# A change to a kernel

A Trainium2 kernel in raw Bass. Each change is traced through the code before it is run; then its result is given, and at the end why.

## The inputs

From the reference program:

~~~python
D_MODEL = 1024
BATCH = 1
SEQ = 256
DEPTH = 2
N_MIXERS = 2
N_META = 16
RWKV_HEAD = 64
RWKV_HEADS = D_MODEL // RWKV_HEAD
DECAY_LORA = max(32, int(round(1.8 * D_MODEL ** 0.5 / 32)) * 32)
AAA_LORA = max(32, int(round(1.8 * D_MODEL ** 0.5 / 32)) * 32)
GATE_LORA = max(32, int(round(0.6 * D_MODEL ** 0.8 / 32)) * 32)
GN_EPS = 64e-5
ATT_HEADS = 16
ATT_KV_HEADS = 4
ATT_HEAD_DIM = D_MODEL // ATT_HEADS
ATT_GROUP = ATT_HEADS // ATT_KV_HEADS
WINDOW = 128
ATT_BLOCK = 128
QKV_WIDTH = (ATT_HEADS + 2 * ATT_KV_HEADS) * ATT_HEAD_DIM
N_BUCKETS = 32
MAX_DISTANCE = 128
N_EXPERTS = 64
TOP_K = 8
N_GROUPS = 8
TOPK_GROUPS = 4
EXPERT_FF = 256
SHARED_FF = 256
ROUTED_SCALE = 2.5
MOE_BLOCK = 256
DEEPNORM_ALPHA = (2 * DEPTH) ** 0.25
DEEPNORM_BETA = (8 * DEPTH) ** -0.25
LN_EPS = 1e-5
N_RWKV_LAYERS = (DEPTH + 1) // 2
N_ATT_LAYERS = DEPTH // 2
kernel_name = 'hybrid_rwkv7_swa_sink_moe_deepnorm'
F32 = jnp.float32
~~~

The reference program's inputs, by name, type and shape:

~~~text
x: float32 [1, 256, 1024]
meta: float32 [16, 1024]
rel_bias: float32 [32, 16]
rwkv_mu: float32 [1, 6, 1024]
rwkv_w0: float32 [1, 1024]
rwkv_w1: float32 [1, 1024, 64]
rwkv_w2: float32 [1, 64, 1024]
rwkv_a0: float32 [1, 1024]
rwkv_a1: float32 [1, 1024, 64]
rwkv_a2: float32 [1, 64, 1024]
rwkv_g1: float32 [1, 1024, 160]
rwkv_g2: float32 [1, 160, 1024]
rwkv_k_k: float32 [1, 1024]
rwkv_k_a: float32 [1, 1024]
rwkv_r_k: float32 [1, 16, 64]
rwkv_w_r: float32 [1, 1024, 1024]
rwkv_w_k: float32 [1, 1024, 1024]
rwkv_w_v: float32 [1, 1024, 1024]
rwkv_w_o: float32 [1, 1024, 1024]
rwkv_lnx_g: float32 [1, 1024]
rwkv_lnx_b: float32 [1, 1024]
attn_w_qkv: float32 [1, 1024, 1536]
attn_b_qkv: float32 [1, 1536]
attn_sinks: float32 [1, 16]
attn_w_o: float32 [1, 1024, 1024]
attn_b_o: float32 [1, 1024]
ln_mix_g: float32 [2, 1024]
ln_mix_b: float32 [2, 1024]
ln_ffn_g: float32 [2, 1024]
ln_ffn_b: float32 [2, 1024]
moe_router: float32 [2, 1024, 64]
moe_bias: float32 [2, 64]
moe_w_gate: float32 [2, 64, 1024, 256]
moe_w_up: float32 [2, 64, 1024, 256]
moe_w_down: float32 [2, 64, 256, 1024]
shared_w_gate: float32 [2, 1024, 256]
shared_w_up: float32 [2, 1024, 256]
shared_w_down: float32 [2, 256, 1024]
~~~

## The kernel

This version passes the check below. Parts that the changes do not touch are left out, as marked.

~~~python
from contextlib import ExitStack
import numpy as np
import concourse.bass as bass
from concourse import mybir
ALU = mybir.AluOpType
ACT = mybir.ActivationFunctionType
AX = mybir.AxisListType
F32 = mybir.dt.float32
I32 = mybir.dt.int32
D = 1024
SEQ = 256
META = 16
T = SEQ + META
P = 128
KC = D // P
TILES = [(0, 128), (128, 128), (256, 16)]
NT = len(TILES)
HEADS = 16
# ... lines 19 to 24 stand in the diff
GLORA = 160
GN_EPS = 64e-5
LN_EPS = 1e-5
EXP_HALF = float(np.exp(-0.5))
ALPHA = float((2 * 2) ** 0.25)
# ... lines 30 to 35 left out
TOPK = 8
# ... lines 37 to 40 left out
SCALE = 2.5
SLOTS = 64
# ... lines 43 to 49 stand in the diff
SLOT = 2048
OUT_OF_RANGE = 65536.0
HIDDEN = -1.0e30
BIASLEN = 2 * T
class Steps:
    def __init__(self, sem, order):
        self.sem, self.first, self.units, n = sem, {}, dict(order), 0
        for name, units in order:
            self.first[name] = n
            n += units
        self.total, self.done = n, 0
    def index(self, name, u=0):
        assert 0 <= u < self.units[name], (name, u)
        return self.first[name] + u
    def at(self, name, u=None):
        return self.sem, self.index(name, self.units[name] - 1 if u is None else u) + 1
    def step(self, name, u=0):
        assert self.index(name, u) == self.done, (name, u, self.index(name, u), self.done)
        self.done += 1
        return self.sem, 1
    def end(self):
        return self.sem, self.total
# ... lines 72 to 82 left out
def hybrid_trunk(nc, I, out):
    with ExitStack() as ctx:
        def sb(name, shape, dt=F32):
            return ctx.enter_context(nc.sbuf_tensor(name, shape, dt))
        def sem(name):
            return ctx.enter_context(nc.semaphore(name))
        ps = ctx.enter_context(nc.psum_tensor("ps", [P, 8, 512], F32))
        ring = sb("ring", [P, RING, SLOT])
        h = sb("h", [P, NT, D])
        lnrow = sb("lnrow", [P, 2, D])
        router = sb("router", [P, 2, KC, E])
        rbias = sb("rbias", [P, 2, E])
        ident = sb("ident", [P, P])
# ... lines 96 to 104 stand in the diff
        up16d = sb("up16d", [P, P])
        low16 = sb("low16", [P, P])
        lowoff = sb("lowoff", [P, P])
        before = sb("before", [P, P])
        notfirst = sb("notfirst", [P, T])
        small = sb("small", [P, 256])
        eps = sb("eps", [P, 2])
# ... lines 112 to 125 left out
        hrows_d = [nc.dram_tensor(f"hrows{l}", (2 * T, D // 2), F32, kind="Internal").ap() for l in range(2)]
# ... lines 127 to 134 left out
        ln_loaded = sem("ln_loaded")
# ... lines 136 to 141 left out
        routed_loaded = [[sem(f"routed_loaded{t}_{j}") for j in range(TOPK // 2)] for t in range(NT - 1)]
        out_stored = sem("out_stored")
# ... lines 144 to 174 left out
        def rw_order(t, who):
# ... lines 176 to 186 left out
                o += {"pe": [(f"m_{t}", live), (f"kv_{t}", live)], "act": [(f"m_{t}", live)],
                      "dve": [(f"kv_{t}", live)]}[who]
# ... lines 189 to 213 stand in the diff
        moe_dve = [Steps(sem(f"route_dve{l}"),
                         [("zero", 2), ("hT", KC), ("choice", 1), ("top2", 24), ("gs", 1), ("rank", 15), ("keep", 1),
                          ("hide", 1), ("mask", 2), ("top8", 6), ("sel", 2), ("sm", 2), ("g0", 1), ("gsum", 1),
# ... lines 217 to 226 stand in the diff
        def heads_in(k):
# ... lines 228 to 233 left out
        for k in range(len(BATCHES)):
# ... lines 235 to 244 left out
            if k:
# ... lines 246 to 255 stand in the diff
        slot_count = [0] * (3 * SETS)
        slot_free = [None] * (3 * SETS)
        landed = {}
# ... lines 259 to 263 left out
        def slot3(s, k=KC):
            return ring[:, s, :].rearrange("p (k n) -> p k n", k=k)
# ... lines 266 to 294 left out
        plan("rwkv", "g2", s, [(ring[:, s, 0:1024], I["rwkv_g2"][0, 0:P]),
                               (ring[0:GLORA - P, s, 1024:2048], I["rwkv_g2"][0, P:GLORA])], rp.at("g"))
        m_slot, kv_slot = s, (n - 1) % RING
        slot_free[m_slot], slot_free[kv_slot] = rp.at(f"s_{NCH - 2}"), rv.at(f"sp_{NCH - 2}")
# ... lines 299 to 305 stand in the diff
                plan(f"moe{l}", f"sh{j}_{l}", 3 + j, [(ring[:, 3 + j, :], w[l].rearrange("(p k) n -> p (k n)", k=KC))],
                     moe_pe[l].at("sg"))
            plan(f"moe{l}", f"sh2_{l}", 5,
                 [(ring[:, 5, :], I["shared_w_down"][l].rearrange("(p j) n -> p (j n)", j=2))], moe_pe[l].at("sd"))
        class Main:
            onehot, values, index = sem("onehot_made"), sem("values_picked"), sem("index_ready")
# ... lines 312 to 353 left out
        A = [view(2176 * i, KC, T) for i in range(10)]
        kkn, cum = A[0], A[9]
        xx, zT = A[1], A[1]
        rT, kT, vT, wT, aT, gT = A[4], A[5], A[6], A[7], A[8], A[9]
        PEX, PIN, PMX = A[2], A[7], A[3]
        bT, bonus, yT = A[8], A[3], A[1]
# ... lines 360 to 364 left out
        UX = 21760 + 2048
# ... lines 366 to 373 left out
        S = [view(UX + 9 * 512 + 256 + 512 * i, PAIRS, HD) for i in range(2)]
# ... lines 375 to 379 left out
        facc = view(2 * 2176, NT, D)
# ... lines 381 to 389 left out
        few_o = [view(UX, D, rows=META), view(25440, D, rows=META)]
# ... lines 391 to 394 left out
        stat = small[:, 184:184 + 36].rearrange("p (t s) -> p t s", t=NT)
        mv = small[:, 220:226].rearrange("p (t s) -> p t s", t=NT)
        std = small[:, 226:229]
        rstd = small[:, 229:232]
# ... lines 399 to 410 left out
        def psum_of(steps, name, u=0):
            return ps[:, steps.index(name, u) % 8, :]
        def bank_free(eng, steps, evac, name, u=0):
# ... lines 414 to 416 left out
            for nm, first in steps.first.items():
                if first <= i < first + steps.units[nm]:
                    eng.wait_ge(*evac(nm, i - first))
        def r_evac(nm, u):
            base = nm.split("_")[0]
            if base == "ba" and not one_block(int(nm[-1])):
# ... lines 423 to 430 stand in the diff
                return rv.at("bonus", u)
            if nm == "mean":
                return rv.at("ym", u)
# ... lines 434 to 442 stand in the diff
                if nm == "lg":
# ... lines 444 to 476 left out
        macc = view(2176, NT, D)
# ... lines 478 to 516 left out
        rt = [view(17000, TOPK, D), view(5248, TOPK, D)]
        few = view(25192, D)
# ... lines 519 to 535 left out
        aacc = view(20750, NT, D)
# ... lines 537 to 885 left out
        def _(sp):
# ... lines 887 to 897 left out
            for l in range(2):
# ... lines 899 to 903 left out
                sp.dma_start(few, routed[l][(T - META) * TOPK:, :]).then_inc(few_loaded, 16)
                rv3 = routed[l].rearrange("(t k) d -> t k d", k=TOPK)
                for t in range(NT - 1):
                    for j in range(TOPK // 2):
                        sp.dma_start(rt[t][:, 2 * j:2 * j + 2, :], rv3[P * t:P * t + P, 2 * j:2 * j + 2, :])\
                            .then_inc(routed_loaded[t][j], 16)
# ... lines 910 to 921 stand in the diff
            nc.gpsimd.memset(ident[:, :], 0.0).then_inc(*consts.step("ones", 0))
            for m in (up16, up16d, up32, up32d, low16, lowoff, before, allones, headones):
                last = nc.gpsimd.memset(m[:, :], 1.0)
            nc.gpsimd.memset(headcol[:, :], 0.0)
# ... lines 926 to 935 left out
            def select(m, blk, op, base, cm, pattern, fill=0.0):
                v = m if blk is None else m.rearrange("p (b n) -> p b n", n=blk)
                nc.gpsimd.affine_select(out=v, in_=v, compare_op=op, fill=fill, base=base, pattern=pattern,
                                        channel_multiplier=cm).then_inc(made, 1)
                count[0] += 1
                pool.wait_ge(made, count[0])
# ... lines 942 to 956 left out
            select(lowoff[:, :], HALF, ALU.is_ge, -HALF, 1, [[-HALF, P // HALF], [0, HALF]])
            select(notfirst[:, 0:256], CHUNK, ALU.is_gt, 0, 0, [[0, 256 // CHUNK], [1, CHUNK]])
# ... lines 959 to 966 stand in the diff
            def load_ln(g, b):
                pool.dma_start(lnrow[:, 0, :], row(g)).then_inc(ln_loaded, 16)
                pool.dma_start(lnrow[:, 1, :], row(b)).then_inc(ln_loaded, 16)
            load_ln(I["ln_mix_g"][0], I["ln_mix_b"][0])
            pool.wait_ge(*rv.at("bias"))
# ... lines 972 to 1039 left out
        def _(pe):
            mm_ = nc.tensor.matmul
            def need(name):
                s, v, slot = landed[name]
                pe.wait_ge(s, v)
                return slot
# ... lines 1046 to 1048 left out
            def R(name, u=0):
                return start(rp, r_evac, name, u)
# ... lines 1051 to 1085 left out
            def head_sums(name, src, steps, ready):
                b = R(name)
# ... lines 1088 to 1101 stand in the diff
            for j in range(4):
                b = R("bias", j)
                mm_(b[0:HEADS, 0:T], relt[:, :], onehot[:, j // 2, T * (j % 2):T * (j % 2) + T], start=True,
                    stop=True).then_inc(*rp.step("bias", j))
# ... lines 1106 to 1155 left out
            for t, (r0, n) in enumerate(TILES):
# ... lines 1157 to 1245 left out
                for name, parts in (("m", 1), ("kv", 2)):
                    banks = [R(f"{name}_{t}", j) for j in range(len(live))]
                    for pr in range(PAIRS):
                        for part in range(parts):
                            for j, b in enumerate(banks):
                                rows = slice(CHUNK * j, CHUNK * j + CHUNK)
# ... lines 1252 to 1264 left out
            for c in range(C8):
                pe.wait_ge(*rv.at(f"y_{NCH - 1}"))
                b = R("mean", c)
                mm_(b[:, 0:T], headones[:, :], yT[:, c, :], start=True, stop=True).then_inc(*rp.step("mean", c))
# ... lines 1269 to 1292 stand in the diff
                for k in range(KC):
                    b = start(st, ev, "hT", k)
                    for t, (r0, n) in enumerate(TILES):
                        hv = h[0:n, t, :].rearrange("p (m k) -> p k m", k=KC)
                        m = nc.tensor.transpose(b[:, r0:r0 + n], hv[:, k, :], ident[0:n, 0:n])
                    m.then_inc(*st.step("hT", k))
# ... lines 1299 to 1321 left out
                for u in range(6):
                    r0, n = TILES[u // 2]
# ... lines 1324 to 1328 left out
                pe.wait_ge(*moe_dve[l].end())
                pe.wait_ge(*moe_act[l].end())
# ... lines 1331 to 1333 left out
                pe.wait_ge(few_loaded, 16 * (l + 1))
# ... lines 1335 to 1340 stand in the diff
                return start(ap, a_evac, name, u)
# ... lines 1342 to 1350 left out
            for t in range(NT - 1):
                r0, n = TILES[t]
# ... lines 1353 to 1389 left out
            def scores(k):
                t, g = BATCHES[k]
                r0, n = TILES[t]
# ... lines 1393 to 1497 left out
        def _(act):
            A_ = nc.scalar.activation
            def got(name, u=0, st=rp):
                act.wait_ge(*st.at(name, u))
                return psum_of(st, name, u)
# ... lines 1503 to 1518 left out
            for c in range(C8):
                b = got("k", c)[:, 0:T]
                nc.scalar.copy(kT[:, c, :], b)
                nc.scalar.activation(kkn[:, c, :], b, ACT.Copy, scale=param(PKK, c))
                A_(tmpN(c), b, ACT.Square, scale=param(PKK, c)).then_inc(*ra.step("k", c))
# ... lines 1524 to 1530 stand in the diff
                act.wait_ge(*rv.at("cumx", c))
                A_(PMX[:, c, :], PMX[:, c, :], ACT.Exp, scale=-EXP_HALF).then_inc(*ra.step("pm", c))
            for c in range(C8):
                A_(PIN[:, c, :], cum[:, c, :], ACT.Exp, scale=EXP_HALF).then_inc(*ra.step("pi", c))
            for c in range(C8):
                A_(PEX[:, c, :], cum[:, c, :], ACT.Exp, scale=-EXP_HALF).then_inc(*ra.step("pp", c))
# ... lines 1537 to 1547 left out
            for t, (r0, n) in enumerate(TILES):
# ... lines 1549 to 1564 left out
                for pair in range(pairs_of(t)):
                    both = (2 * pair, 2 * pair + 1)
# ... lines 1567 to 1593 left out
                    for g in both:
# ... lines 1595 to 1599 left out
                        nc.scalar.copy(bT[hr, prs, cols], by_pair).then_inc(*ra.step(nm))
# ... lines 1601 to 1620 stand in the diff
                for t, (r0, n) in enumerate(TILES):
                    nc.scalar.copy(stage[0:n, t, :].rearrange("p (k m) -> p k m", k=KC),
                                   h[0:n, t, :].rearrange("p (m k) -> p k m", k=KC)).then_inc(staged, 1)
                rows = hrows_d[l].rearrange("(t r) d -> t (r d)", r=2)
# ... lines 1625 to 1628 left out
                for t, (r0, n) in enumerate(TILES):
                    b = got("lg", t, moe_pe[l])
                    A_(score[0:n, t, :], b[0:n, 0:E], ACT.Sigmoid).then_inc(*sa.step("sc", t))
                for j in range(2):
                    b = got("sg", j, moe_pe[l])
                    A_(shid[:, j, :], b[:, 0:T], ACT.Silu).then_inc(*sa.step("sg", j))
                act.wait_ge(*moe_dve[l].end())
# ... lines 1636 to 1642 stand in the diff
            def bias_rows(dst, t, j, keys, plane, heads):
                first = TILES[t][0] - TILES[j][0] - TILES[j][1] + T + keys.start
                act.dma_start(dst, bass.AP(biasd.tensor, plane * BIASLEN + first,
                                           heads + [[1, keys.stop - keys.start]])).then_inc(bias_loaded, 16)
            real, meta = slice(0, P - META), slice(P - META, P)
            for par in range(2):
                heads = [[4 * BIASLEN, PAIRS], [1, META]]
                rows = hank[2][:, par, :]
# ... lines 1651 to 1690 left out
            for k, (t, g) in enumerate(BATCHES):
# ... lines 1692 to 1703 left out
                if t == 2:
                    nc.scalar.copy(turned_of(k)[0:META, 2, :, :], b[0:META, 0:256].rearrange("p (i m) -> p i m", i=2))\
                        .then_inc(*aa.step(f"pt{k}"))
                else:
                    nc.scalar.copy(turned_of(k)[:, t, :, :], b.rearrange("p (i m) -> p i m", i=4))\
                        .then_inc(*aa.step(f"pt{k}"))
# ... lines 1710 to 1726 stand in the diff
            V = nc.vector
            def got(name, u=0, st=rp):
                dve.wait_ge(*st.at(name, u))
                return psum_of(st, name, u)
# ... lines 1731 to 1736 stand in the diff
            def mixes(m):
# ... lines 1738 to 1754 left out
                V.tensor_copy(brow[:, j // 2, T * (j % 2):T * (j % 2) + T], got("bias", j)[0:HEADS, 0:T])\
# ... lines 1756 to 1777 left out
                                       op0=ALU.mult, op1=ALU.mult).then_inc(*rv.step("rk", c))
# ... lines 1779 to 1785 stand in the diff
            for c in range(C8):
                dve.wait_ge(*rv.at("b", c))
                V.scalar_tensor_tensor(out=zT[:, c, :], in0=kkn[:, c, :], scalar=-1.0, in1=PMX[:, c, :],
# ... lines 1789 to 1835 left out
            for t, (r0, n) in enumerate(TILES):
# ... lines 1837 to 1852 left out
                for pair in range(pairs_of(t)):
                    both = (2 * pair, 2 * pair + 1)
# ... lines 1855 to 1896 left out
                for j in range(len(live)):
                    V.tensor_copy(KVS[j], got(f"kv_{t}", j).rearrange("p (c m) -> p c m", c=PAIRS))\
# ... lines 1899 to 1961 stand in the diff
                def fin(ins, name, u=0):
                    ins.then_inc(*st.step(name, u))
                    dve.wait_ge(*st.at(name, u))
                V.memset(score, 0.0).then_inc(*st.step("zero", 0))
                V.memset(values, 0.0).then_inc(*st.step("zero", 1))
# ... lines 1967 to 2033 left out
                for u in range(6):
                    r0, n = TILES[u // 2]
                    cs = slice(512 * (u % 2), 512 * (u % 2) + 512)
# ... lines 2037 to 2043 left out
                es = end_dve[l]
                for half in range(2):
                    dve.wait_ge(*end_pe[l].at("few", half))
                    cs = slice(512 * half, 512 * half + 512)
# ... lines 2048 to 2060 stand in the diff
            for t in range(NT - 1):
                V.tensor_copy(hank[t][:, :, 0], sinks).then_inc(*av.step("sink", t))
# ... lines 2063 to 2100 left out
            for k, (t, g) in enumerate(BATCHES):
# ... lines 2102 to 2116 left out
                V.reciprocal(rden[k % 2][:, 0:heads_in(k)], dens[k % 2][:, 0:heads_in(k)]).then_inc(*av.step(f"den{k}"))
                if k:
                    normalised(k - 1)
# ... lines 2120 to 2155 stand in the diff
        'rwkv_g1', 'rwkv_g2', 'rwkv_k_k', 'rwkv_k_a', 'rwkv_r_k', 'rwkv_w_r', 'rwkv_w_k', 'rwkv_w_v', 'rwkv_w_o',
        'rwkv_lnx_g', 'rwkv_lnx_b', 'attn_w_qkv', 'attn_b_qkv', 'attn_sinks', 'attn_w_o', 'attn_b_o', 'ln_mix_g',
# ... lines 2158 to 2171 left out
    out = nc.dram_tensor("out_0", (1, SEQ, D), _mybir.dt.float32, kind="ExternalOutput").ap()
# ... lines 2173 to 2175 left out
~~~

## The check

Each version is built for the chip and then run in the instruction-level simulator with its race detector on. The run must end, and the outputs must be finite and agree with the reference within bounds. A version can fail by a data race, a semaphore race, a deadlock, NaN or inf, wrong values, a read of memory that it has not written, or a refusal by the build. The simulator fills memory that was never written with NaN and refuses most reads of bytes that still belong to an earlier tile. The race detector takes semaphore waits and drains, with what follows from them, as order. Queue order serves between TensorE's matmuls and transposes, except in the row-tile case below; on another engine it does not order a compute instruction's write after an earlier compute instruction's read, whatever the distance. It also counts as data races, when nothing orders them, two engines on one PSUM bank and 32-partition quadrant, reads included; two matmuls from different row tiles of one tiling mode into one bank and quadrant; and two Pool instructions in which different Q7 cores both read or both write the same 16 partitions, the cores being counted from each operand's start partition. A wait on an engine's compute instruction covers its earlier compute instructions. Most reads of SBUF or PSUM bytes last written under another tensor's name are refused, padding included.

## Change 1, to the kernel above

~~~diff
--- before.py
+++ after.py
@@ -19,6 +19,7 @@
 HD = 64
 PAIRS = HEADS // 2
 CHUNK = 32
+QUARTER = T // 4
 HALF = 16
 NCH = -(-T // CHUNK)
 LORA = 64
@@ -43,7 +44,6 @@
 UNROLL = 8
 HEAD = 5
 TAIL = 3
-LN_STEPS = 8
 ARENA = 30400
 SETS = 4
 RING = 6
@@ -96,9 +96,9 @@
         anti = sb("anti", [P, P])
         allones = sb("allones", [P, P])
         headones = sb("headones", [P, P])
-        headcol = sb("headcol", [P, 2 * (KC - 1) + HEADS])
-        headrow = sb("headrow", [HEADS, D])
-        headnorm = sb("headnorm", [HEADS, T])[:, :]
+        headcol = sb("headcol", [P, 2 * (KC - 1) + 2 * HEADS])
+        headrow = sb("headrow", [P, D])
+        headnorm = sb("headnorm", [P, QUARTER])[:, :]
         up16 = sb("up16", [P, P])
         up32 = sb("up32", [P, P])
         up32d = sb("up32d", [P, P])
@@ -189,25 +189,30 @@
             if t == NT - 1 and who != "act":
                 o += state_order(NCH - 1, who)
             return o
+        LN_TILE = (("st0", 1), ("st1", 1), ("mv", 1), ("sub", 1), ("rec", 1), ("out", 1))
+        def ln_steps(t, halves=True):
+            return [(f"{n}_{t}", u) for n, u in (((("res0", 1),) + LN_TILE[0:1] + (("res1", 1),) + LN_TILE[1:])
+                                                 if halves else (("res0", 1),) + LN_TILE)]
         C8 = KC
         rp = Steps(sem("rwkv_pe"), [("xT", C8), ("par", 1), ("wh", 1), ("k", C8), ("bias", 4), ("w", C8),
                                     ("ah", 1), ("n2s", 1), ("a", C8), ("r", C8), ("n2", C8), ("v", C8),
                                     ("bon", C8), ("gh", 2), ("g", C8)]
                    + per_tile(lambda t: rw_order(t, "pe"))
-                   + [("mean", C8), ("vars", 1), ("var", C8), ("o", 9)])
+                   + [("mean", C8), ("vars", 4), ("var", C8), ("o0", 2), ("fw", 1), ("o1_0", 1), ("o1_1", 1)])
         ra = Steps(sem("rwkv_act"), [("xT", C8), ("wh", 1), ("k", C8), ("w", C8), ("ah", 1), ("n2s", 1),
                                      ("a", C8), ("pm", C8), ("pi", C8), ("pp", C8), ("k2t", C8), ("r", C8),
                                      ("v", C8), ("gh", 2), ("g", C8)]
                    + per_tile(lambda t: rw_order(t, "act"))
-                   + [("ysq", C8), ("std", 1), ("few", 4), ("ln", 1)])
+                   + [("ysq", C8), ("std", 1), ("std0", 1), ("fw", 4), ("std2", 1), ("std1", 1)])
         rv = Steps(sem("rwkv_dve"), [("pad", 1)] + [s for c in range(C8) for s in ((f"xx{c}", 1), (f"mix1_{c}", 1))]
                    + [("par", 1), ("omk", 1), ("mix2", C8), ("mix4", C8), ("mix0", C8), ("bias", 4),
                       ("cum", C8), ("cumx", C8), ("mix3", C8), ("rnm", 1), ("rn", 1), ("k2", C8), ("rk", C8),
                       ("mix5", C8), ("kk", C8), ("b", C8), ("z", C8), ("pc", 2), ("bh", C8), ("rh", C8),
                       ("bonus", C8), ("s0", 1)]
                    + per_tile(lambda t: rw_order(t, "dve"))
-                   + [("ym", C8), ("yr", 1), ("yn", C8), ("yb", C8), ("yo", C8), ("res", 9),
-                      ("ln", LN_STEPS)])
+                   + [("ym", C8), ("yr", 1)]
+                   + [(f"{n}{c}", 1) for c in range(C8) for n in ("yn", "yb", "yo")]
+                   + ln_steps(0) + ln_steps(2, False) + ln_steps(1))
         moe_pe = [Steps(sem(f"route_pe{l}"), [("hT", KC), ("lg", NT), ("sg", 4), ("pos", 4), ("sd", 6)])
                   for l in range(2)]
         moe_act = [Steps(sem(f"route_act{l}"), [("sc", NT), ("sg", 2)]) for l in range(2)]
@@ -217,10 +222,14 @@
                           ("grec", 2), ("g1", 1),
                           ("g2", 1), ("kr", 3), ("kr2", 1), ("dest", 3), ("tok", 3), ("pos", 3), ("pos2", 1),
                           ("max", 1), ("maxi", 1), ("sd", 6)]) for l in range(2)]
-        end_act = [Steps(sem(f"combine_act{l}"), [("ln", 1)]) for l in range(2)]
-        end_pe = [Steps(sem(f"combine_pe{l}"), [("few", 2)]) for l in range(2)]
-        end_dve = [Steps(sem(f"combine_dve{l}"), [("few", 2), ("sum", TOPK * (NT - 1)), ("ln", LN_STEPS)])
-                   for l in range(2)]
+        ON_PE, ON_DVE_FIRST, ON_DVE_LAST = (0, 1, 3, 5), (2, 4), (6, 7)
+        NORM = ("st0", "st1", "mv", "sub", "rec", "out")
+        def norm_steps(t):
+            return [(f"{n}_{t}", 1) for n in NORM]
+        end_act = [Steps(sem(f"combine_act{l}"), [("std2", 1), ("std0", 1), ("std1", 1)]) for l in range(2)]
+        end_pe = [Steps(sem(f"combine_pe{l}"), [("few", 2), ("sum0", 2), ("sum1", 2)]) for l in range(2)]
+        end_dve = [Steps(sem(f"combine_dve{l}"), [("few", 2)] + norm_steps(2) + [("sum0", 6)] + norm_steps(0)
+                         + [("sum1", 6)] + norm_steps(1)) for l in range(2)]
         NK = [128, 256, 272]
         BATCHES = [(2, 0)] + [(t, g) for t in (1, 0) for g in range(KV)]
         LAST = len(BATCHES) - 1
@@ -246,10 +255,6 @@
                 ab_pe += [(f"pv{k - 1}", 1)]
                 ab_dve += [(f"nm{k - 1}", 1)]
         ab_pe += [("o1_0", 1), (f"pv{LAST}", 1), ("o1_1", 1), ("oT0", 2), ("fw", 1), ("o0_0", 1), ("o0_1", 1)]
-        LN_TILE = (("st0", 1), ("st1", 1), ("mv", 1), ("sub", 1), ("rec", 1), ("out", 1))
-        def ln_steps(t, halves=True):
-            return [(f"{n}_{t}", u) for n, u in (((("res0", 1),) + LN_TILE[0:1] + (("res1", 1),) + LN_TILE[1:])
-                                                 if halves else (("res0", 1),) + LN_TILE)]
         ab_act += [("oT0", 2), ("std1", 1), ("fw", 4), ("std2", 1), ("std0", 1)]
         ab_dve += [(f"nm{LAST}", 1)] + ln_steps(1) + ln_steps(2, False) + ln_steps(0)
         ap, aa, av = (Steps(sem("attn_pe"), ab_pe), Steps(sem("attn_act"), ab_act), Steps(sem("attn_dve"), ab_dve))
@@ -299,7 +304,7 @@
         n += 2
         for q in range(4):
             plan("rwkv", f"o{q}", n % RING, [(slot3(n % RING), w_nat(I["rwkv_w_o"][0], 256 * q, 256))],
-                 rp.at("o"))
+                 rp.at("o1_0" if q < 2 else "o1_1"))
             n += 1
         def plan_shared(l):
             for j, w in enumerate((I["shared_w_gate"], I["shared_w_up"])):
@@ -423,8 +428,6 @@
                 return rv.at(nm.replace("ba", "off"), u)
             if nm in rv.first and (nm not in ra.first):
                 return rv.at(nm, u)
-            if nm == "n2":
-                return rv.at("kk", u)
             if nm in ("xT", "r", "k", "v", "wh", "w", "ah", "a", "gh", "g", "n2s") or nm.startswith("tr"):
                 return ra.at(nm, u)
             if nm == "bon":
@@ -434,9 +437,15 @@
             if nm == "vars":
                 return ra.at("std")
             if nm == "var":
-                return rv.at("yn", u)
-            if nm == "o":
-                return rv.at("res", u)
+                return rv.at(f"yn{u | 3}")
+            if nm == "n2":
+                return rv.at("kk", u | 3)
+            if nm == "fw":
+                return ra.at("fw")
+            if nm == "o0":
+                return rv.at(f"res{u}_0")
+            if nm in ("o1_0", "o1_1"):
+                return rv.at(f"res{nm[3]}_1")
             return ra.at(nm, u)
         def m_evac(l):
             def f(nm, u):
@@ -910,12 +919,12 @@
                 if l == 0:
                     static("attn")
             o = out[0]
-            sp.wait_ge(*end_dve[1].at("ln", LN_STEPS - 3))
+            sp.wait_ge(*end_dve[1].at("out_2"))
+            sp.dma_start(o[2 * P - META:SEQ, :], h[0:16, 2, :]).then_inc(out_stored, 16)
+            sp.wait_ge(*end_dve[1].at("out_0"))
             sp.dma_start(o[0:P - META, :], h[META:P, 0, :]).then_inc(out_stored, 16)
-            sp.wait_ge(*end_dve[1].at("ln", LN_STEPS - 2))
+            sp.wait_ge(*end_dve[1].at("out_1"))
             sp.dma_start(o[P - META:2 * P - META, :], h[:, 1, :]).then_inc(out_stored, 16)
-            sp.wait_ge(*end_dve[1].at("ln", LN_STEPS - 1))
-            sp.dma_start(o[2 * P - META:SEQ, :], h[0:16, 2, :]).then_inc(out_stored, 16)
             sp.wait_ge(out_stored, 48)
         @block.gpsimd
         def _(pool):
@@ -959,8 +968,10 @@
             select(notfirst[:, 256:T], None, ALU.is_gt, 0, 0, [[1, T - 256]])
             nc.gpsimd.memset(headcol[0:HD, 2 * (KC - 1):2 * (KC - 1) + 1], 1.0)
             nc.gpsimd.memset(headcol[HD:P, 2 * (KC - 1) + 1:2 * (KC - 1) + 2], 1.0)
-            select(headrow[:, :], None, ALU.is_ge, 0, -HD, [[1, D]])
-            select(headrow[:, :], None, ALU.is_ge, HD - 1, HD, [[-1, D]])
+            for j in range(4):
+                rows = headrow[32 * j:32 * j + 32, :]
+                select(rows, None, ALU.is_ge, 0, -HD, [[1, D]])
+                select(rows, None, ALU.is_ge, HD - 1, HD, [[-1, D]])
             select(few_sum, None, ALU.is_ge, 0, 1, [[-TOPK, META]])
             select(few_sum, None, ALU.is_ge, TOPK - 1, -1, [[TOPK, META]])
             pool.nop().then_inc(*consts.step("made"))
@@ -1088,14 +1099,22 @@
                 for c in range(C8):
                     pe.wait_ge(*steps.at(ready, c))
                     first = 2 * (KC - 1 - c)
-                    m = mm_(b[0:HEADS, 0:T], headcol[:, first:first + HEADS], src(c), start=(c == 0),
-                            stop=(c == C8 - 1))
-                m.then_inc(*rp.step(name))
+                    for j in range(4):
+                        m = mm_(b[32 * j:32 * j + 32, 0:QUARTER], headcol[:, first:first + 32],
+                                src(c)[:, QUARTER * j:QUARTER * j + QUARTER], start=(c == 0), stop=(c == C8 - 1),
+                                tile_position=(0, 32 * j))
+                        if c == C8 - 1 and rp.units[name] > j:
+                            m.then_inc(*rp.step(name, j))
             def to_channels(name):
-                for c in range(C8):
-                    b = R(name, c)
-                    mm_(b[:, 0:T], headrow[:, P * c:P * c + P], headnorm, start=True, stop=True)\
-                        .then_inc(*rp.step(name, c))
+                for first in (0, 4):
+                    banks = [R(name, first + j) for j in range(4)]
+                    for c in range(4):
+                        for j, b in enumerate(banks):
+                            m = mm_(b[:, QUARTER * c:QUARTER * c + QUARTER],
+                                    headrow[32 * j:32 * j + 32, P * (first + c):P * (first + c) + P],
+                                    headnorm[32 * j:32 * j + 32, :], start=True, stop=True, tile_position=(32 * j, 0))
+                            if c == 3:
+                                m.then_inc(*rp.step(name, first + j))
             lora_in("w", 1, lambda k: rv.at(f"mix1_{k}"))
             proj("k", 2)
             pe.wait_ge(hidden_row, 1)
@@ -1269,24 +1288,28 @@
             head_sums("vars", lambda c: A[0][:, c, :], ra, "ysq")
             pe.wait_ge(*rv.at("yr"))
             to_channels("var")
-            pe.wait_ge(*rv.at("yo"))
-            def out_projection(steps, group, src, slots):
+            def out_weights(half):
+                s = need(f"o{2 * half}")
+                assert need(f"o{2 * half + 1}") == s + 1
+                return ring[:, s:s + 2, :]
+            both = [(R("o0", half), out_weights(half)) for half in range(2)]
+            for c in range(C8):
+                pe.wait_ge(*rv.at(f"yo{c}"))
+                for half, (b, w) in enumerate(both):
+                    m = mm_(b, yT[:, c, 0:P], w[:, :, 256 * c:256 * c + 256], start=(c == 0), stop=(c == C8 - 1))
+                    if c == C8 - 1:
+                        m.then_inc(*rp.step("o0", half))
+            b = R("fw")
+            for c in range(C8):
                 for q in range(4):
-                    s = need(f"{slots}{q}")
-                    for t in range(NT - 1):
-                        r0 = TILES[t][0]
-                        b = group("o", 2 * q + t)
-                        for c in range(C8):
-                            m = mm_(b[:, 0:256], src[:, c, r0:r0 + P], slot3(s)[:, c, :], start=(c == 0),
-                                    stop=(c == C8 - 1))
-                        m.then_inc(*steps.step("o", 2 * q + t))
-                b = group("o", 8)
+                    m = mm_(b[32 * q:32 * q + META, 0:256], yT[:, c, TILES[-1][0]:T],
+                            slot3(landed[f"o{q}"][2])[:, c, :], start=(c == 0), stop=(c == C8 - 1))
+            m.then_inc(*rp.step("fw"))
+            for half in range(2):
+                b, w = R(f"o1_{half}"), out_weights(half)
                 for c in range(C8):
-                    for q in range(4):
-                        m = mm_(b[32 * q:32 * q + META, 0:256], src[:, c, TILES[-1][0]:T],
-                                slot3(landed[f"{slots}{q}"][2])[:, c, :], start=(c == 0), stop=(c == C8 - 1))
-                m.then_inc(*steps.step("o", 8))
-            out_projection(rp, R, yT, "o")
+                    m = mm_(b, yT[:, c, P:2 * P], w[:, :, 256 * c:256 * c + 256], start=(c == 0), stop=(c == C8 - 1))
+                m.then_inc(*rp.step(f"o1_{half}"))
             def moe(l, prev_dve):
                 st, ev = moe_pe[l], m_evac(l)
                 pe.wait_ge(*prev_dve.end())
@@ -1335,6 +1358,14 @@
                 for half in range(2):
                     mm_(ps[0:META, 6 + half, :], few_sum, few[:, 512 * half:512 * half + 512], start=True,
                         stop=True).then_inc(*end_pe[l].step("few", half))
+                for t in range(NT - 1):
+                    for k in ON_PE:
+                        pe.wait_ge(routed_loaded[t][k // 2], 16 * (l + 1))
+                        for half in range(2):
+                            m = mm_(ps[:, 2 * t + half, :], ident[:, :], rt[t][:, k, 512 * half:512 * half + 512],
+                                    start=(k == ON_PE[0]), stop=(k == ON_PE[-1]))
+                            if k == ON_PE[-1]:
+                                m.then_inc(*end_pe[l].step(f"sum{t}", half))
             moe(0, rv)
             pe.wait_ge(*end_dve[0].end())
             def G(name, u=0):
@@ -1524,7 +1555,7 @@
             for c in range(C8):
                 A_(wT[:, c, :], got("w", c)[:, 0:T], ACT.Sigmoid, bias=param(PW0, c)).then_inc(*ra.step("w", c))
             nc.scalar.copy(ahid, got("ah")[0:LORA, 0:T]).then_inc(*ra.step("ah"))
-            A_(headnorm, got("n2s")[0:HEADS, 0:T], ACT.Sqrt).then_inc(*ra.step("n2s"))
+            A_(headnorm, got("n2s")[:, 0:QUARTER], ACT.Sqrt).then_inc(*ra.step("n2s"))
             for c in range(C8):
                 A_(aT[:, c, :], got("a", c)[:, 0:T], ACT.Sigmoid, bias=param(PA0, c)).then_inc(*ra.step("a", c))
             for c in range(C8):
@@ -1601,20 +1632,24 @@
                 for j in range(len(carried(t))):
                     nc.scalar.copy(M[j], got(f"m_{t}", j).rearrange("p (c m) -> p c m", c=PAIRS))\
                         .then_inc(*ra.step(f"m_{t}", j))
+            A_(small[:, 250:251], eps[:, 0:1], ACT.Sqrt)
             for c in range(C8):
                 act.wait_ge(*rv.at("ym", c))
                 A_(A[0][:, c, :], yT[:, c, :], ACT.Square, scale=HD ** -0.5).then_inc(*ra.step("ysq", c))
-            A_(headnorm, got("vars")[0:HEADS, 0:T], ACT.Sqrt, bias=eps[0:HEADS, 1:2]).then_inc(*ra.step("std"))
-            def ln(sa, sv):
-                act.wait_ge(*sv.at("ln", 2))
-                A_(std, mv[:, :, 1], ACT.Sqrt, bias=eps[:, 0:1]).then_inc(*sa.step("ln"))
+            A_(headnorm, got("vars")[:, 0:QUARTER], ACT.Sqrt, bias=eps[:, 1:2]).then_inc(*ra.step("std"))
+            def deviation(t, sa, sv):
+                n = TILES[t][1]
+                act.wait_ge(*sv.at(f"mv_{t}"))
+                A_(std[0:n, t:t + 1], mv[0:n, t, 1:2], ACT.Sqrt, bias=eps[0:n, 0:1]).then_inc(*sa.step(f"std{t}"))
             def copy_few(st, sa, dst):
-                b = got("o", 8, st)
+                b = got("fw", 0, st)
                 for q in range(4):
                     nc.scalar.copy(dst[:, 256 * q:256 * q + 256], b[32 * q:32 * q + META, 0:256])\
-                        .then_inc(*sa.step("few", q))
+                        .then_inc(*sa.step("fw", q))
+            deviation(0, ra, rv)
             copy_few(rp, ra, few_o[0])
-            ln(ra, rv)
+            deviation(2, ra, rv)
+            deviation(1, ra, rv)
             def moe(l, prev_dve):
                 sa = moe_act[l]
                 act.wait_ge(*prev_dve.end())
@@ -1636,7 +1671,11 @@
                 set_main(l)
                 act_experts(act, main)
                 act_spill(act, l)
-                ln(end_act[l], end_dve[l])
+                for t in (2, 0, 1):
+                    n = TILES[t][1]
+                    act.wait_ge(*end_dve[l].at(f"mv_{t}"))
+                    A_(std[0:n, t:t + 1], mv[0:n, t, 1:2], ACT.Sqrt, bias=eps[0:n, 0:1])\
+                        .then_inc(*end_act[l].step(f"std{t}"))
             moe(0, rv)
             act.wait_ge(*end_dve[0].end())
             act.wait_ge(bias_stored, 16)
@@ -1710,17 +1749,10 @@
             for half in range(2):
                 nc.scalar.copy(oT[:, 4 * half:4 * half + 4, 0:P],
                                got("oT0", half, ap).rearrange("p (c m) -> p c m", c=4)).then_inc(*aa.step("oT0", half))
-            def deviation(t):
-                n = TILES[t][1]
-                act.wait_ge(*av.at(f"mv_{t}"))
-                A_(std[0:n, t:t + 1], mv[0:n, t, 1:2], ACT.Sqrt, bias=eps[0:n, 0:1]).then_inc(*aa.step(f"std{t}"))
-            deviation(1)
-            b = got("fw", 0, ap)
-            for q in range(4):
-                nc.scalar.copy(few_o[1][:, 256 * q:256 * q + 256], b[32 * q:32 * q + META, 0:256])\
-                    .then_inc(*aa.step("fw", q))
-            deviation(2)
-            deviation(0)
+            deviation(1, aa, av)
+            copy_few(ap, aa, few_o[1])
+            deviation(2, aa, av)
+            deviation(0, aa, av)
             moe(1, av)
         @block.vector
         def _(dve):
@@ -1731,6 +1763,12 @@
             V.memset(relt_hidden, HIDDEN).then_inc(hidden_row, 1)
             V.memset(hT[:, :, 0:1], 0.0).then_inc(*rv.step("pad"))
             dve.wait_ge(*rv.at("pad"))
+            def quarters(v):
+                return v.rearrange("p (j n) -> p j n", j=4)
+            def spread(name, c):
+                dve.wait_ge(*rp.at(name, c | 3))
+                first = rp.index(name, c & 4) % 8
+                return ps[:, first:first + 4, QUARTER * (c % 4):QUARTER * (c % 4) + QUARTER]
             def mix(m, k):
                 return V.scalar_tensor_tensor(out=xm[MIXBUF[m]][:, k, :], in0=xx[:, k, :], scalar=mu[:, m, k:k + 1],
                                               in1=hT[:, k, 1:T + 1], op0=ALU.mult, op1=ALU.add)
@@ -1779,7 +1817,8 @@
             dve.wait_ge(*rp.at("r"))
             mixes(5)
             for c in range(C8):
-                V.tensor_tensor(kkn[:, c, :], kkn[:, c, :], got("n2", c)[:, 0:T], ALU.mult).then_inc(*rv.step("kk", c))
+                V.tensor_tensor(quarters(kkn[:, c, :]), quarters(kkn[:, c, :]), spread("n2", c), ALU.mult)\
+                    .then_inc(*rv.step("kk", c))
             dve.wait_ge(*rv.at("kk"))
             for c in range(C8):
                 V.tensor_tensor(bT[:, c, :], kkn[:, c, :], aT[:, c, :], ALU.mult).then_inc(*rv.step("b", c))
@@ -1899,63 +1938,53 @@
                         .then_inc(*rv.step(f"kv_{t}", j))
             state(NCH - 1)
             dve.wait_ge(*rv.at(f"y_{NCH - 1}"))
-            dve.wait_ge(*rp.at("mean"))
             for c in range(C8):
                 V.scalar_tensor_tensor(out=yT[:, c, :], in0=got("mean", c)[:, 0:T], scalar=-1.0 / HD,
                                        in1=yT[:, c, :], op0=ALU.mult, op1=ALU.add).then_inc(*rv.step("ym", c))
             dve.wait_ge(*ra.at("std"))
             V.reciprocal(headnorm, headnorm).then_inc(*rv.step("yr"))
-            for c in range(C8):
-                V.tensor_tensor(yT[:, c, :], yT[:, c, :], got("var", c)[:, 0:T], ALU.mult).then_inc(*rv.step("yn", c))
             dve.wait_ge(bonus_shifted, KC)
             for c in range(C8):
-                dve.wait_ge(*rv.at("yn", c))
+                V.tensor_tensor(quarters(yT[:, c, :]), quarters(yT[:, c, :]), spread("var", c), ALU.mult)\
+                    .then_inc(*rv.step(f"yn{c}"))
+                dve.wait_ge(*rv.at(f"yn{c}"))
                 V.scalar_tensor_tensor(out=yT[:, c, :], in0=yT[:, c, :], scalar=param(PLG, c), in1=bonus[:, c, :],
-                                       op0=ALU.mult, op1=ALU.add).then_inc(*rv.step("yb", c))
-            for c in range(C8):
-                dve.wait_ge(*rv.at("yb", c))
-                V.tensor_tensor(yT[:, c, :], yT[:, c, :], gT[:, c, :], ALU.mult).then_inc(*rv.step("yo", c))
-            dve.wait_ge(*rv.at("yo"))
+                                       op0=ALU.mult, op1=ALU.add).then_inc(*rv.step(f"yb{c}"))
+                dve.wait_ge(*rv.at(f"yb{c}"))
+                V.tensor_tensor(yT[:, c, :], yT[:, c, :], gT[:, c, :], ALU.mult).then_inc(*rv.step(f"yo{c}"))
+            def normalise(sv, sa, acc, t, add):
+                n = TILES[t][1]
+                for half in range(2):
+                    if t < NT - 1 or not half:
+                        add(half, slice(512 * half, 512 * half + 512) if t < NT - 1 else slice(0, D))\
+                            .then_inc(*sv.step(f"res{half}_{t}"))
+                        dve.wait_ge(*sv.at(f"res{half}_{t}"))
+                    V.bn_stats(stat[0:n, t, 6 * half:6 * half + 6], acc[:, 512 * half:512 * half + 512])\
+                        .then_inc(*sv.step(f"st{half}_{t}"))
+                dve.wait_ge(*sv.at(f"st1_{t}"))
+                V.bn_aggr(mv[0:n, t, :], stat[0:n, t, :]).then_inc(*sv.step(f"mv_{t}"))
+                dve.wait_ge(*sv.at(f"mv_{t}"))
+                V.scalar_tensor_tensor(out=acc, in0=acc, scalar=mv[0:n, t, 0:1], in1=lnrow[0:n, 0, :],
+                                       op0=ALU.subtract, op1=ALU.mult).then_inc(*sv.step(f"sub_{t}"))
+                dve.wait_ge(*sa.at(f"std{t}"))
+                V.reciprocal(rstd[0:n, t:t + 1], std[0:n, t:t + 1]).then_inc(*sv.step(f"rec_{t}"))
+                dve.wait_ge(*sv.at(f"rec_{t}"))
+                V.scalar_tensor_tensor(out=h[0:n, t, :], in0=acc, scalar=rstd[0:n, t:t + 1], in1=lnrow[0:n, 1, :],
+                                       op0=ALU.mult, op1=ALU.add).then_inc(*sv.step(f"out_{t}"))
             dve.wait_ge(h_loaded, 64)
-            def residual(steps, st, sa, few_o, acc):
-                for q in range(4):
-                    for t in range(NT - 1):
-                        b = got("o", 2 * q + t, st)
-                        V.scalar_tensor_tensor(out=acc[:, t, 256 * q:256 * q + 256],
-                                               in0=h[:, t, 256 * q:256 * q + 256], scalar=ALPHA,
-                                               in1=b[:, 0:256], op0=ALU.mult, op1=ALU.add)\
-                            .then_inc(*steps.step("res", 2 * q + t))
-                dve.wait_ge(*sa.at("few"))
-                V.scalar_tensor_tensor(out=acc[0:META, NT - 1, :], in0=h[0:META, NT - 1, :], scalar=ALPHA, in1=few_o,
-                                       op0=ALU.mult, op1=ALU.add).then_inc(*steps.step("res", 8))
-            def ln(steps, sa, acc, which):
-                for t, (r0, n) in enumerate(TILES):
-                    for j in range(2):
-                        m = V.bn_stats(stat[0:n, t, 6 * j:6 * j + 6], acc[0:n, t, 512 * j:512 * j + 512])
-                m.then_inc(*steps.step("ln", 0))
-                dve.wait_ge(*steps.at("ln", 0))
-                V.memset(mv, 1.0).then_inc(*steps.step("ln", 1))
-                dve.wait_ge(*steps.at("ln", 1))
-                for t, (r0, n) in enumerate(TILES):
-                    m = V.bn_aggr(mv[0:n, t, :], stat[0:n, t, :])
-                m.then_inc(*steps.step("ln", 2))
-                dve.wait_ge(*steps.at("ln", 2))
-                dve.wait_ge(ln_loaded, 32 * which)
-                for t, (r0, n) in enumerate(TILES):
-                    m = V.scalar_tensor_tensor(out=acc[0:n, t, :], in0=acc[0:n, t, :], scalar=mv[0:n, t, 0:1],
-                                               in1=lnrow[0:n, 0, :], op0=ALU.subtract, op1=ALU.mult)
-                m.then_inc(*steps.step("ln", 3))
-                dve.wait_ge(*sa.at("ln"))
-                V.reciprocal(rstd, std).then_inc(*steps.step("ln", 4))
-                dve.wait_ge(*steps.at("ln", 4))
-                for t, (r0, n) in enumerate(TILES):
-                    V.scalar_tensor_tensor(out=h[0:n, t, :], in0=acc[0:n, t, :], scalar=rstd[0:n, t:t + 1],
-                                           in1=lnrow[0:n, 1, :], op0=ALU.mult, op1=ALU.add)\
-                        .then_inc(*steps.step("ln", 5 + t))
-                dve.wait_ge(*steps.at("ln"))
-            residual(rv, rp, ra, few_o[0], facc)
-            dve.wait_ge(*rv.at("res"))
-            ln(rv, ra, facc, 1)
+            dve.wait_ge(ln_loaded, 32)
+            for t in (0, 2, 1):
+                n = TILES[t][1]
+                def add(half, cs):
+                    if t == NT - 1:
+                        dve.wait_ge(*ra.at("fw"))
+                        projected = few_o[0]
+                    else:
+                        projected = got("o0", half) if t == 0 else got(f"o1_{half}")
+                    return V.scalar_tensor_tensor(out=facc[0:n, t, cs], in0=h[0:n, t, cs], scalar=ALPHA, in1=projected,
+                                                  op0=ALU.mult, op1=ALU.add)
+                normalise(rv, ra, facc[0:n, t, :], t, add)
+            dve.wait_ge(*rv.end())
             def moe(l):
                 st = moe_dve[l]
                 sp_ = moe_pe[l]
@@ -2048,13 +2077,48 @@
                     V.tensor_tensor(macc[0:META, NT - 1, cs], macc[0:META, NT - 1, cs], ps[0:META, 6 + half, :],
                                     ALU.add).then_inc(*es.step("few", half))
                 dve.wait_ge(*es.at("few"))
+                dve.wait_ge(ln_loaded, 32 * (2 + 2 * l))
+                def norm_tile(t):
+                    n = TILES[t][1]
+                    acc = macc[0:n, t, :]
+                    for half in range(2):
+                        V.bn_stats(stat[0:n, t, 6 * half:6 * half + 6], acc[:, 512 * half:512 * half + 512])\
+                            .then_inc(*es.step(f"st{half}_{t}"))
+                    dve.wait_ge(*es.at(f"st1_{t}"))
+                    V.bn_aggr(mv[0:n, t, :], stat[0:n, t, :]).then_inc(*es.step(f"mv_{t}"))
+                    dve.wait_ge(*es.at(f"mv_{t}"))
+                    V.scalar_tensor_tensor(out=acc, in0=acc, scalar=mv[0:n, t, 0:1], in1=lnrow[0:n, 0, :],
+                                           op0=ALU.subtract, op1=ALU.mult).then_inc(*es.step(f"sub_{t}"))
+                    dve.wait_ge(*end_act[l].at(f"std{t}"))
+                    V.reciprocal(rstd[0:n, t:t + 1], std[0:n, t:t + 1]).then_inc(*es.step(f"rec_{t}"))
+                    dve.wait_ge(*es.at(f"rec_{t}"))
+                    V.scalar_tensor_tensor(out=h[0:n, t, :], in0=acc, scalar=rstd[0:n, t:t + 1], in1=lnrow[0:n, 1, :],
+                                           op0=ALU.mult, op1=ALU.add).then_inc(*es.step(f"out_{t}"))
+                norm_tile(NT - 1)
                 for t in range(NT - 1):
-                    for k in range(TOPK):
+                    acc = macc[:, t, :]
+                    u = 0
+                    def add(k):
                         dve.wait_ge(routed_loaded[t][k // 2], 16 * (l + 1))
-                        V.tensor_tensor(macc[:, t, :], macc[:, t, :], rt[t][:, k, :], ALU.add)\
-                            .then_inc(*es.step("sum", TOPK * t + k))
-                        dve.wait_ge(*es.at("sum", TOPK * t + k))
-                ln(es, end_act[l], macc, 2 + 2 * l)
+                        if u:
+                            dve.wait_ge(*es.at(f"sum{t}", u - 1))
+                        V.tensor_tensor(acc, acc, rt[t][:, k, :], ALU.add).then_inc(*es.step(f"sum{t}", u))
+                    for k in ON_DVE_FIRST:
+                        add(k)
+                        u += 1
+                    dve.wait_ge(*es.at(f"sum{t}", u - 1))
+                    for half in range(2):
+                        dve.wait_ge(*end_pe[l].at(f"sum{t}", half))
+                        cs = slice(512 * half, 512 * half + 512)
+                        V.tensor_tensor(acc[:, cs], acc[:, cs], ps[:, 2 * t + half, :], ALU.add)\
+                            .then_inc(*es.step(f"sum{t}", u))
+                        u += 1
+                    for k in ON_DVE_LAST:
+                        add(k)
+                        u += 1
+                    dve.wait_ge(*es.at(f"sum{t}"))
+                    norm_tile(t)
+                dve.wait_ge(*es.end())
             moe(0)
             dve.wait_ge(attn_loaded, 16 * 4)
             V.tensor_scalar(bq8, bqkv, 0.125, None, ALU.mult).then_inc(*av.step("bq"))
@@ -2120,36 +2184,16 @@
             normalised(LAST)
             dve.wait_ge(attn_base, NT)
             dve.wait_ge(ln_loaded, 32 * 3)
-            def norm_tile(t, projected):
+            for t in (1, 2, 0):
                 n = TILES[t][1]
-                acc = aacc[0:n, t, :]
-                for half in range(2):
-                    cs = slice(512 * half, 512 * half + 512)
-                    name = f"res{half}_{t}"
+                def add(half, cs):
                     if t == NT - 1:
-                        if not half:
-                            V.tensor_tensor(acc, acc, projected(0), ALU.add).then_inc(*av.step(name))
-                            dve.wait_ge(*av.at(name))
+                        dve.wait_ge(*aa.at("fw"))
+                        projected = few_o[1]
                     else:
-                        V.tensor_tensor(acc[:, cs], acc[:, cs], projected(half), ALU.add).then_inc(*av.step(name))
-                        dve.wait_ge(*av.at(name))
-                    V.bn_stats(stat[0:n, t, 6 * half:6 * half + 6], acc[:, cs]).then_inc(*av.step(f"st{half}_{t}"))
-                dve.wait_ge(*av.at(f"st1_{t}"))
-                V.bn_aggr(mv[0:n, t, :], stat[0:n, t, :]).then_inc(*av.step(f"mv_{t}"))
-                dve.wait_ge(*av.at(f"mv_{t}"))
-                V.scalar_tensor_tensor(out=acc, in0=acc, scalar=mv[0:n, t, 0:1], in1=lnrow[0:n, 0, :],
-                                       op0=ALU.subtract, op1=ALU.mult).then_inc(*av.step(f"sub_{t}"))
-                dve.wait_ge(*aa.at(f"std{t}"))
-                V.reciprocal(rstd[0:n, t:t + 1], std[0:n, t:t + 1]).then_inc(*av.step(f"rec_{t}"))
-                dve.wait_ge(*av.at(f"rec_{t}"))
-                V.scalar_tensor_tensor(out=h[0:n, t, :], in0=acc, scalar=rstd[0:n, t:t + 1], in1=lnrow[0:n, 1, :],
-                                       op0=ALU.mult, op1=ALU.add).then_inc(*av.step(f"out_{t}"))
-            def few_projected(half):
-                dve.wait_ge(*aa.at("fw"))
-                return few_o[1]
-            norm_tile(1, lambda half: got(f"o1_{half}", 0, ap))
-            norm_tile(NT - 1, few_projected)
-            norm_tile(0, lambda half: got(f"o0_{half}", 0, ap))
+                        projected = got(f"o{t}_{half}", 0, ap)
+                    return V.tensor_tensor(aacc[0:n, t, cs], aacc[0:n, t, cs], projected, ALU.add)
+                normalise(av, aa, aacc[0:n, t, :], t, add)
             dve.wait_ge(*av.end())
             moe(1)
 _INS = ['x', 'meta', 'rel_bias', 'rwkv_mu', 'rwkv_w0', 'rwkv_w1', 'rwkv_w2', 'rwkv_a0', 'rwkv_a1', 'rwkv_a2',
~~~

### Trace

1. Hunks in order.
 - `QUARTER = T // 4` = 68 is added and `LN_STEPS` goes.
 - `headcol` becomes 46 columns wide, `headrow` [128, 1024], `headnorm` [128, 68].
 - `rp`, `ra` and `rv` tails are rewritten: `vars` has 4 units, `n2s` keeps 1, `o` splits into `o0`, `fw`, `o1_0`, `o1_1`; yn, yb and yo are interleaved; the layer norm becomes per tile.
 - The end steps gain `sum0`/`sum1` on PE, and `ln_steps` moves up.
 - Slots for `o{q}` are freed by `o1_0`/`o1_1`.
 - `r_evac` changes for `var`, `n2`, `fw`, `o0`, `o1_*`.
 - Output stores are reordered to 2, 0, 1.
 - Pool selects for `headrow` run four times, at start partitions 0, 32, 64, 96.
 - `head_sums` writes four column tiles of one bank; `to_channels` uses four row tiles on four banks.
 - The output projection is split by half, and PE sums routed experts into banks 0 to 3.
 - ACT reads all 128 partitions of `n2s` and `vars`; deviations are per tile.
 - DVE reads through `spread`; `normalise` and `norm_tile` replace `residual` and `ln`.

2. Pool constants. `headcol` is zeroed, then columns 14 and 15 get ones. The window `headcol[:, first:first + 32]` has first = 14 at c=0, ending at 46, and first = 0 at c=7. The one of rows 0..63 lands in window column 2c. This fits the width. In `headrow`, quadrant row p keeps n with 64p <= n <= 64p+63; rows 16..31 of each quadrant become zero. Each select ends with `pool.wait_ge(made, count[0])`, so a write at start partition 32 by different Q7 cores follows completed earlier Pool work. The initial fill of `headrow` is in left-out lines.

3. Step numbers before `n2`: xT 0..7, par 8, wh 9, k 10..17, bias 18..21, w 22..29, ah 30, n2s 31, a 32..39, r 40..47, n2 48..55. For `spread("n2", c)`: c=0 gives 48 % 8 = 0, slice 0:4; c=4 gives 52 % 8 = 4, slice 4:8. Both stay inside eight banks. For `var` the base depends on left-out `rw_order` lines, so the alignment cannot be formed here.

4. `head_sums("n2s", ...)`. Bank is 31 % 8 = 7. For c=0, j=0..3 the outputs are partitions 0:32, 32:64, 64:96, 96:128, columns 0:68, each with `start` true. `first_mm` clears only its own quadrant of the bank, so four groups open in four quadrants do not disturb each other; the Trainium skill's PSUM page states that for different quadrants. Different column tiles may also share a bank. The accumulation itself is sound.

5. Which matmul carries the increment? The lines are `for j in range(4):` with, inside it, `if c == C8 - 1 and rp.units[name] > j: m.then_inc(*rp.step(name, j))`. At c=7:
 - j=0: units 1 > 0, so the matmul on partitions 0:32 raises the semaphore to 32.
 - j=1: 1 > 1 is false, no increment.
 - j=2 and j=3: none either.
 So the only increment of `n2s` sits on the first of the last four matmuls. The three matmuls after it, writing partitions 32:128 of bank 7 with `stop` true, are issued later.

6. Who reads, and on which wait? ACT runs `A_(headnorm, got("n2s")[:, 0:QUARTER], ACT.Sqrt)`. `got` is `act.wait_ge(*st.at(name, u))` with u=0, and `at("n2s", 0)` is value 31 + 1 = 32. That is met by the j=0 matmul. The read spans all 128 partitions of bank 7, columns 0:68, including quadrants 1, 2 and 3. Does another ACT wait close it? The ACT line before waits on `ah`, index 30, which is earlier still. The matmul's own increment covers earlier matmuls, not later ones. The next PE increments (`a`, values from 33) are awaited only after this read, by `got("a", c)`. Nothing orders the j=1..3 matmuls of c=7 before ACT's read. It is both a read against unordered writes of the same bytes and two engines in one bank and quadrant.

7. The same test at `vars`. Here units is 4, so j=0..3 give four increments at index V..V+3. ACT uses `got("vars")`, u=0, which waits for V + 1, again only the j=0 matmul, then reads `[:, 0:QUARTER]` over 128 partitions. A second instance of the same gap. Raising the units to 4 only moves the later steps; it does not move the wait.

8. `to_channels`. Row tile j writes only bank j of its group, four column blocks of 68 making 272; no bank gets two row tiles within the group. The increment is at c=3 per bank. DVE's `spread` waits `rp.at(name, c | 3)`, the last bank of the group, and all earlier matmuls are covered. Evacuation `kk` at `u | 3` waits until all four DVE reads are done. This side closes, in contrast with step 7.

9. Output projection. `o0` waits `yo{c}` for c=0..7 and `fw` and `o1_*` follow; evacuations of the banks eight steps back are `yn3` and `yn7`, which come before the waits already needed. No cycle appears. `assert need(...) == s + 1` depends on a left-out slot counter.

10. Layer norm per tile. `res`, `st`, `mv`, `sub`, `rec`, `out` are each awaited before the dependent DVE op, and `std{t}` waits `mv_{t}`. ACT order 0, fw, 2, 1 fits DVE order 0, 2, 1. At the combine, PE waits `routed_loaded` and marks each half on its k=5 matmul; DVE waits `end_pe[l].at(f"sum{t}", half)` before reading bank 2t+half. The PE order few, sum0, sum1 matches the step list.

11. Weighing. The unordered ACT read of bank 7 at `n2s` stands on printed lines and is met early, in the rwkv phase; `vars` repeats it later. Stale partial sums could also make values wrong, but the missing order exists on every schedule and the race detector would see it first. Left-out lines hold alignment and slot counts, and nothing printed suggests an earlier refusal by the build. The forecast is a data race between PE's column-tile matmuls and ACT's read.

Verdict before the run: it fails with a data race (chance of passing: 4 in 100).

### Result

The version failed with a data race.

~~~text
PsumBankConflict: PSUM bank conflict (core 0): Activation READ(ps) and the earlier PE WRITE(ps) both use PSUM bank 7, partitions 32-63, and nothing orders them: the earlier instruction is PE instruction #147 and engine Activation is only synchronized with PE instructions through #146.
Prior Instruction I-1819 :  PE Matmult out=[dt.float32@ps_set+134656:[[4096, 32], [1, 68]]] in=[dt.float32@arena_set+15028:[[30400, 128], [1, 68]], dt.float32@headcol_set:[[46, 128], [1, 32]]] start_tensor_calc=False stop_tensor_calc=True tile_size=(128, 32) tile_position=(0, 32) 
Current Instruction I-7630 : ACT Activation wait:S[rwkv_pe]>=32 out=[dt.float32@headnorm_set:[[68, 128], [1, 68]]] in=[dt.float32@ps_set+3584:[[4096, 128], [1, 68]], 0, 1, 0] func=ActivationFunctionType.Sqrt  update:S[rwkv_act]++1
~~~

## Trying a fix

Steps 5 and 6 found this: `S[rwkv_pe]>=32` is raised by PE #146 on partitions 0:32. PE #147, at (0, 32), writes partitions 32-63 of bank 7 unordered before I-7630 reads them. Step 7's `vars` gap needs the same cure.

~~~diff
--- before.py
+++ after.py
@@ -1104,6 +1104,6 @@
                                 src(c)[:, QUARTER * j:QUARTER * j + QUARTER], start=(c == 0), stop=(c == C8 - 1),
                                 tile_position=(0, 32 * j))
-                        if c == C8 - 1 and rp.units[name] > j:
-                            m.then_inc(*rp.step(name, j))
+                        if c == C8 - 1 and j >= 4 - rp.units[name]:
+                            m.then_inc(*rp.step(name, j - 4 + rp.units[name]))
             def to_channels(name):
                 for first in (0, 4):
@@ -1637,4 +1637,5 @@
                 act.wait_ge(*rv.at("ym", c))
                 A_(A[0][:, c, :], yT[:, c, :], ACT.Square, scale=HD ** -0.5).then_inc(*ra.step("ysq", c))
+            act.wait_ge(*rp.at("vars"))
             A_(headnorm, got("vars")[:, 0:QUARTER], ACT.Sqrt, bias=eps[:, 1:2]).then_inc(*ra.step("std"))
             def deviation(t, sa, sv):
~~~

With one unit, only j=3 increments `n2s`, so value 32 covers all four quadrants. `vars` keeps four increments and its bank; `rp.at("vars")` waits for the fourth, while `got("vars")` still names the first unit's bank. Totals and later banks are unchanged, and no wait closes a cycle. The risk is a second fault behind this one: the bank alignment of `var`, the weight slots, or the new sums in banks 0 to 3, all resting partly on left-out lines. Chance of passing: 77 in 100.

The patched version passed the check.

The run confirms both hunks together; neither was tested alone, and the patched version was not run on a chip. The patch cures the fault and gives up no part of the change: all column tiles stay, and ACT waits only for tiles it reads. The wait inside `got("vars")` is now redundant but harmless. The forecast's risks at `var` alignment and the weight slots were guesses at left-out lines, and the run raised neither.

## Why change 1 failed

Rule: a wait covers the signalling matmul and, as the check text says, the earlier ones; it does not cover later ones. Before the change each trip of `head_sums` issued one matmul, and `m.then_inc(*rp.step(name))` stood after the loop, so the last write carried the increment.

A chip would be exposed too. The Trainium skill's PSUM page says that two engines on one bank and quadrant at once raise `PSUM_COLLISION` and that colliding readers mostly get wrong data; a read ahead of the last matmul can also take an unfinished sum.

The trace in hindsight. The forecast was right, by the real cause: steps 5 and 6 decided it.

Step 10 is false in "are each awaited": no printed line waits on `sub_{t}` or `st0_{t}`. The later waits on `rec_{t}` and `st1_{t}` cover them, so its conclusion holds.

Step 7's second gap, at `vars`, was not reached by the failing run. Its code shows the same missing order, and the patched version closes it with the wait on `rp.at("vars")`. Bank alignment of `var` (step 3), the fill of `headrow` (step 2) and the slot counter (step 9) rested on left-out lines. The patched version leaves all three as they were, and its pass raised no complaint about them.

To carry over. When one matmul is split into several column tiles of a bank and its reader widens to all partitions, check that the awaited semaphore value is raised by the last tile's matmul or a later one, or that other waits order that matmul before the read, for every unit count the helper serves.
